# A change to a kernel

A Trainium2 kernel in raw Bass. Each change is traced through the code before it is run; then its result is given, and at the end why.

## The inputs

From the reference program:

~~~python
D_MODEL = 1024
BATCH = 1
SEQ = 256
DEPTH = 2
HEAD_DIM = 64
ATTN_SCALE = HEAD_DIM ** -0.5
SWA_HEADS = D_MODEL // 128
SWA_KV_HEADS = SWA_HEADS // 4
SWA_GROUP = SWA_HEADS // SWA_KV_HEADS
SWA_WINDOW = 128
SWA_BLOCK = 128
SC_WIDTH = D_MODEL // 2
SC_KSIZE = 3
MOBA_HEADS = D_MODEL // 128
MOBA_BLOCK = 256
MOBA_TOPK = 3
MOBA_QCHUNK = 32
N_ALIBI_HEADS = SWA_HEADS + MOBA_HEADS
FFN_HIDDEN = -(-8 * D_MODEL // (3 * 256)) * 256
ALPHA = (2 * DEPTH) ** 0.25
BETA = (8 * DEPTH) ** -0.25
LN_EPS = 1e-5
A_Q = SWA_HEADS * HEAD_DIM
A_KV = SWA_KV_HEADS * HEAD_DIM
C_QKV = MOBA_HEADS * HEAD_DIM
PROJ_SIZES = (A_Q, A_KV, A_KV,
              SC_WIDTH, SC_WIDTH, SC_WIDTH,
              C_QKV, C_QKV, C_QKV,
              D_MODEL, D_MODEL, D_MODEL)
PROJ_SPLITS = tuple(int(s) for s in np.cumsum(PROJ_SIZES)[:-1])
PROJ_WIDTH = int(sum(PROJ_SIZES))
CTX_LEN = 256
GRID_W = 64
EPS = 1e-6
HALF = 0.5
D_FF = 2816
N_ADA = 9
CONV_CH = 384
CONV_K = 31
N_HEADS = 8
def setup_inputs(seed=0):
    out = dict(first_inputs(seed))
    for name, value in second_inputs(seed + 1).items():
        if name != "x":
            out[name + "_2"] = value
    return out
def setup_inputs(seed=0):
    import zlib
    import numpy as np
    out = dict(_drawn_inputs(seed))
    spreads = {}
    factors = {'attn_sinks': 8.0,
     'ctx_2': 4.66,
     'g_ffn1_2': 8.0,
     'g_mix_2': 8.0,
     'b_dw_2': 32.433,
     'ln_g_conv_2': 46.503,
     'ln_b_conv_2': 51.507,
     'b_pw_conv_2': 32.049,
     'g_qnorm_2': 8.0,
     'w_uq_2': 2.749,
     'g_kvnorm_2': 8.0,
     'b_fourier_2': 31.445,
     'b_bgate_2': 24.105,
     'g_ffn2_2': 8.0,
     'g_final_2': 7.764}
    for name, (base, spread) in spreads.items():
        noise = np.random.default_rng([zlib.crc32(name.encode()), seed]).standard_normal(out[name].shape)
        drawn = base * np.exp(spread * noise) if base else spread * noise
        out[name] = jnp.asarray(drawn.astype(out[name].dtype))
    for name, factor in factors.items():
        out[name] = (out[name] * factor).astype(out[name].dtype)
    return out
~~~

## The kernel

This version passes the check below. Parts that the changes do not touch are left out, as marked.

~~~python
from contextlib import ExitStack
import numpy as np
import concourse.bass as bass
from concourse import mybir
ALU = mybir.AluOpType
ACT = mybir.ActivationFunctionType
F32 = mybir.dt.float32
F32R = mybir.dt.float32r
AX_X = mybir.AxisListType.X
P = 128
L = 2
D = 1024
DT = D // P
S = 256
QT = S // P
HD = 64
H = 8
FF = 2816
# ... lines 19 to 26 stand in the diff
SLOTS = 4
AHEAD = 3
SLOT = 8 * P
NADA = 9
CT = 3
# ... lines 32 to 34 left out
QK = HD + ROPE
QLT, KVT = 3, 2
# ... lines 37 to 63 left out
class Plan:
    def __init__(self):
        self.start, self.count, self.kt, self.offset = {}, {}, [], []
        at = 0
# ... lines 68 to 74 left out
        self.ada, at, loads = {}, 0, [0] * 4
# ... lines 76 to 86 left out
    def freed(self, u):
        return u // SLOTS
class Tally:
    def __init__(self, eng, sem):
        self.eng, self.sem, self.n, self.per, self.it = eng, sem, 0, 0, 0
    def add(self, ins, k=1):
        ins.then_inc(self.sem, k)
        self.n += k
        return ins
    def wait(self, k=0):
        self.n += k
        self.eng.wait_ge(self.sem, self.n + self.per * self.it)
    def enter(self, it, per):
        self.it, self.per, self.at = it, per, self.n
# ... lines 101 to 111 left out
        for t, per in tallies:
            t.enter(i, per)
        body(i)
        for t, _ in tallies:
            t.leave(iters)
def columns(parts):
    out, at = {}, 0
    for name, n in parts:
        out[name] = (at, n)
        at += n
    return out, at
PAR1, NPAR1 = columns([("ln1_g", L * DT), ("ln1_b", L * DT), ("ln2_g", L * DT), ("ln2_b", L * DT),
                       ("conv_w", L * 3 * 4), ("sinks", L * H * QT)])
PAR2, NPAR2 = columns([("g_ffn1", L * DT), ("g_mix", L * DT), ("g_ffn2", L * DT), ("w_dw", L * TAPS * CT),
                       ("b_dw", L * CT), ("ln_g", L * CT), ("ln_b", L * CT), ("b_pw", L * DT),
# ... lines 127 to 133 stand in the diff
    plan = Plan()
    U = plan.start
    T2 = 2 * S
    with ExitStack() as ctx:
        def sem(name):
            return ctx.enter_context(nc.semaphore(name))
        def sb(where, name, shape, dt=F32):
            return where.enter_context(nc.sbuf_tensor(name, shape, dt))
# ... lines 142 to 152 left out
        small = sb(ctx, "small", [P, 5, H * QT])
        smallc = sb(ctx, "smallc", [P, 3, H * QT])
        ident, ones = cst0[:, 0:P], cst0[:, P:2 * P]
        ln_eps, rms_eps = cst0[:, 2 * P:2 * P + 1], cst0[:, 2 * P + 1:2 * P + 2]
        one = ExitStack()
        gates = sb(one, "gates", [P, 24, S])
        qa = sb(one, "qa", [P, 4, S])
        ka = sb(one, "ka", [P, S])
        va = sb(one, "va", [P, QT, P])
        qc = sb(one, "qc", [P, 4, S])
        kc = sb(one, "kc", [P, 4, S])
        vc = sb(one, "vc", [P, QT, 4 * P])
        bbb = sb(one, "bbb", [P, 12, S])
        x1 = sb(one, "x1", [P, DT, S])
        x1hi = sb(one, "x1hi", [P, DT, S], F32R)
        x1lo = sb(one, "x1lo", [P, DT, S], F32R)
        y1hi = sb(one, "y1hi", [P, 12, S], F32R)
        y1lo = sb(one, "y1lo", [P, 12, S], F32R)
        lg = sb(one, "lg", [P, 2 * H, S])
# ... lines 172 to 182 stand in the diff
        yhi = sb(two, "yhi", [P, 9, T2], F32R)
        ylo = sb(two, "ylo", [P, 9, T2], F32R)
        big1 = sb(two, "big1", [P, DT, T2])
        big2 = sb(two, "big2", [P, DT, T2])
# ... lines 187 to 208 left out
        banks = [ctx.enter_context(nc.psum_tensor(f"bank{b}", [P, 512], F32)) for b in range(SLOTS)]
        aux = ctx.enter_context(nc.psum_tensor("aux", [P, 4, 512], F32))
        banks += [aux[:, b, :] for b in range(4)]
        def p1(name, l, n):
            at, _ = PAR1[name]
            return par1[:, at + l * n:at + (l + 1) * n]
        def p2(name, l, n):
            at, _ = PAR2[name]
# ... lines 217 to 223 stand in the diff
        s_low = sem("unit_low_ready")
        s_used = sem("unit_used")
        s_free = [sem(f"bank_read{s}") for s in range(SLOTS)]
        s_ada_land = [sem(f"ada_landed{s}") for s in range(4)]
# ... lines 228 to 230 left out
        s_const = sem("constants_landed")
# ... lines 232 to 238 left out
        s_sread = sem("scores_read")
        s_prob = sem("probs_ready")
        s_outv = sem("out_ready")
        s_aval = sem("act_value_ready")
        s_mid = sem("first_block_out")
        s_ahi = sem("act_high_ready")
        s_sq = sem("squares_ready")
        s_nsq = sem("norm_squares_ready")
        s_aop = sem("act_operand_ready")
        s_pt = sem("turned_probs_ready")
        s_stat = sem("sum_ready")
        s_mean = sem("token_value_ready")
# ... lines 251 to 256 stand in the diff
        s_csq = sem("conv_squares_ready")
        s_cdev = sem("conv_deviation_ready")
        s_cmean = sem("conv_mean_ready")
        s_cvar = sem("conv_variance_ready")
# ... lines 261 to 268 left out
        def after(u):
            return s_free[u % SLOTS], plan.freed(u) + 1
# ... lines 271 to 274 left out
        def _(sp):
            def load(u, it=0, per=0):
# ... lines 277 to 283 left out
                sp.dma_start(raw[:, u % SLOTS, 0:n], src.rearrange("(p n) -> p n", p=P)).then_inc(s_land[u % SLOTS], 16)
            def run(u0, n, per):
                iters = n // per
                if iters > 1:
                    with sp.Fori(0, iters - 1) as i:
                        for j in range(per):
                            load(u0 + j, i, per)
                for u in range(u0 + max(iters - 1, 0) * per, u0 + n):
                    load(u)
            load(0)
            load(1)
            sp.dma_start(x1[:, :, :], xT.rearrange("p (t s) -> p t s", t=DT)).then_inc(s_x, 16)
            for u in range(2, SLOTS):
                load(u)
# ... lines 298 to 311 stand in the diff
            for m in range(DT):
                sp.wait_ge(s_outv, m + 1)
                sp.dma_start(out[:, m * S:(m + 1) * S], big1[:, m, S:T2]).then_inc(s_out, 16)
            sp.wait_ge(s_out, 16 * DT)
        @block.gpsimd
        def _(pool):
            free = {"up00": ("merge0", 23), "up10": ("merge1", 23), "fup100": ("down12", 7),
                    "fup200": ("bout0", 0), "fup110": ("fdown202", 7)}
            pool.wait_ge(s_used, SLOTS)
            pool.dma_start(cs[:, :, :], c_d.rearrange("p (s d) -> p s d", s=2)).then_inc(s_c, 16)
            for name, (first, per, _, _) in plan.ada.items():
                if name in free:
                    stage, j = free[name]
                    pool.wait_ge(*after(U[stage] + j))
                if name == "fup100":
                    pool.wait_ge(s_mid, DT)
                def load(r, i):
                    n = P * D
                    at = (first + r) * n
                    src = w_ada[at:at + n] if i is None else w_ada[bass.ds(per * n * i + at, n)]
                    to = ring(name)[r]
# ... lines 333 to 343 left out
        def _(act):
            val, stat, turned, head = (Tally(act, s) for s in (s_val, s_stat, s_turned, s_head))
            sc = nc.scalar
            def high(u, it=0, per=0):
                if u >= plan.units:
                    return
                act.wait_ge(s_land[u % SLOTS], 16 * (u // SLOTS + 1) + 16 * (per // SLOTS) * it)
                if u >= SLOTS:
                    act.wait_ge(s_used, u - SLOTS + 1 + per * it)
                n = plan.kt[u] * P
                sc.copy(whi[:, u % SLOTS, 0:n], raw[:, u % SLOTS, 0:n]).then_inc(s_high, 1)
            def stream(u0, n, per, evac, tallies=()):
                iters = n // per
                def body(i):
                    for j in range(per):
                        evac(j, i)
                        high(u0 + j + AHEAD, i, per)
                repeat(act, iters - 1, body, tallies)
                for j in range(per):
                    evac(j, iters - 1)
                    high(u0 + n - per + j + AHEAD)
            def done(u0, j, i, per):
                act.wait_ge(s_used, u0 + j + per * i + 1)
            def bank(u0, j):
                return banks[(u0 + j) % SLOTS]
            def read(u0, j):
                return s_free[(u0 + j) % SLOTS]
            high(0)
            high(1)
            act.wait_ge(s_x, 16)
            for m in range(DT):
# ... lines 375 to 399 stand in the diff
                def evac(j, i):
                    k = j // 2
                    if j % 2 == 0:
                        done(u0, j, i, 4)
                        sc.activation(sg(k)[:, c0:c1], bank(u0, j)[:, c0:c1], ACT.Silu).then_inc(read(u0, j), 1)
                    else:
                        act.wait_ge(*after_at(u0, j, i, 4))
                        sc.copy(ht[:, 2 * i + k, c0:c1], hid(k)[:, c0:c1]).then_inc(s_ahi, 1)
                stream(u0, plan.count[f"{stage}{c}"], 4, evac)
            def norm1(g, b, last):
                sc.preload_act_table(ACT.Sqrt)
                for m in range(0, DT, 2):
                    val.wait(1)
                    sc.activation(lg[:, m:m + 2, :], x1[:, m:m + 2, :], ACT.Square).then_inc(s_nsq, 1)
                stat.wait(1)
                sc.activation(tok[:, 1, 0:QT], aux[:, 0:QT, 0], ACT.Sqrt, bias=ln_eps, scale=1.0 / D).then_inc(s_aval, 1)
                for m in range(DT):
# ... lines 417 to 419 left out
                    if last:
                        sc.activation(h[:, m, S:T2], lg[:, m, :], ACT.Identity, bias=bm, scale=gm).then_inc(s_mid, 1)
                    else:
                        sc.activation(x1hi[:, m, :], lg[:, m, :], ACT.Identity, bias=bm, scale=gm)
                        sc.activation(x1[:, m, :], lg[:, m, :], ACT.Identity, bias=bm, scale=gm).then_inc(s_ahi, 1)
            for l in range(L):
# ... lines 426 to 428 left out
                for j in range(18):
                    high(u0 + j + AHEAD)
                    done(u0, j, 0, 0)
                    if j == 5:
                        sc.copy(va[:, :, :], bank(u0, j)[:, 0:S].rearrange("p (t c) -> p t c", t=QT)
                                ).then_inc(read(u0, j), 1)
                    elif j >= 14:
                        t, first = j % 2, j - j % 2
                        sc.copy(vc[:, t, (first - 14) * P:(first - 12) * P],
                                bank(u0, first)[:, t * S:(t + 1) * S]).then_inc(read(u0, first + 1 - t), 1)
# ... lines 439 to 470 stand in the diff
                for c, n in enumerate(CHUNKS):
                    hidden(f"up{l}", c, 0, S, lambda k: lg[:, k, :], lambda k: lg[:, 2 + k, :], y1hi)
                    stream(U[f"down{l}{c}"], 8, 4, lambda j, i: None)
                norm1(p1("ln2_g", l, DT), p1("ln2_b", l, DT), l == L - 1)
            act.wait_ge(s_mid, DT)
            def square(m, c0, u0):
                if u0:
                    act.wait_ge(*after(u0 + m))
# ... lines 479 to 484 left out
            def norm2(l, which, c0, ready):
# ... lines 486 to 489 left out
                sc.activation(tok[:, 1, c0 // P:4], aux[:, c0 // P:4, 0], ACT.Sqrt, bias=rms_eps,
                              scale=1.0 / D).then_inc(s_aval, 1)
                if which is None:
                    return
                for m in range(DT):
                    val.wait(1)
                    for s in range(c0 // S, 2):
                        cols = slice(s * S, (s + 1) * S)
                        ins = sc.activation(uhi[:, m, cols], big1[:, m, cols], ACT.Identity,
                                            bias=mods(l, 3 * which)[:, m, s:s + 1])
# ... lines 500 to 507 left out
            def attention2(l, s):
# ... lines 509 to 511 left out
                def exp(n):
                    val.wait(1)
                    sc.activation(pp[:, n % 2, 0:nk], score_bank[n % 3][:, 0:nk], ACT.Exp, bias=small[:, 1, n:n + 1],
                                  scale=QK ** -0.5, accum_out=small[:, 2, n:n + 1]).then_inc(s_aval, 1)
# ... lines 516 to 638 left out
        def _(dve):
# ... lines 640 to 642 left out
            def low(u, it=0, per=0):
                if u >= plan.units:
                    return
                dve.wait_ge(s_high, u + 1 + per * it)
                n = plan.kt[u] * P
                ve.tensor_tensor(wlo[:, u % SLOTS, 0:n], raw[:, u % SLOTS, 0:n],
                                 whi[:, u % SLOTS, 0:n].bitcast(F32), ALU.subtract).then_inc(s_low, 1)
            def stream(u0, n, per, evac, tallies=()):
                iters = n // per
                def body(i):
                    for j in range(per):
                        evac(j, i)
                        low(u0 + j + AHEAD, i, per)
                repeat(dve, iters - 1, body, tallies)
                for j in range(per):
                    evac(j, iters - 1)
                    low(u0 + n - per + j + AHEAD)
            def done(u0, j, i, per):
                dve.wait_ge(s_used, u0 + j + per * i + 1)
            def bank(u0, j):
                return banks[(u0 + j) % SLOTS]
            def read(u0, j):
                return s_free[(u0 + j) % SLOTS]
            def rest(dst, src, hi):
                ve.tensor_tensor(dst, src, hi.bitcast(F32), ALU.subtract).then_inc(s_split, 1)
            def chained(ins):
                step.add(ins)
                step.wait()
            nothing = lambda j, i: None
# ... lines 672 to 678 left out
            def ada(name, j, i):
                first, per, loads, before = plan.ada[name]
                for o in range(2 * per):
# ... lines 682 to 686 left out
                    if o == 0 and not (isinstance(i, int) and before + i == 0):
                        dve.wait_ge(s_ada_mod, i + before)
                    if not (isinstance(i, int) and first + o + i == 0):
                        dve.wait_ge(s_ada_sum, 2 * per * i + (2 * first + o))
                    out_ = waste2 if name[0] == "f" else waste1
                    ve.tensor_tensor_reduce(out_, ring(name)[r],
                                            cs[:, s, :].rearrange("p (a b) -> p a b", a=out_.shape[1]), 1.0, 0.0,
                                            ALU.mult, ALU.add, sums[:, o:o + 1]).then_inc(s_ada_sum, 1)
                if j == 3:
                    dve.wait_ge(s_ada_sum, 2 * per * i + 2 * (first + per))
                    ve.tensor_tensor(
                        mod[:, :, :, :].rearrange("p l t s -> p (l t) s")[:, bass.ds(per * i + first, per), :],
# ... lines 699 to 741 stand in the diff
                    step.add(ve.tensor_tensor(bbb[:, 0:4, :], bbb[:, 0:4, :], bbb[:, 8:12, :], ALU.mult))
                elif part < 4:
                    w = p1("conv_w", l, 12)
                    step.wait()
                    k, d = 3 - part, part - 1
                    for j in range(4):
                        wk = w[:, 4 * k + j:4 * k + j + 1]
                        if d == 0:
                            ins = ve.tensor_scalar(bbb[:, 8 + j, :], bbb[:, j, :], wk, None, ALU.mult)
                        else:
                            ins = ve.scalar_tensor_tensor(bbb[:, 8 + j, d:S], bbb[:, j, 0:S - d], wk,
                                                          bbb[:, 8 + j, d:S], ALU.mult, ALU.add)
                        step.add(ins)
                elif part == 4:
                    step.wait()
                    ve.tensor_tensor(bbb[:, 8:12, :], bbb[:, 8:12, :], bbb[:, 4:8, :], ALU.mult).then_inc(s_val, 1)
                else:
                    ahi.wait(1)
                    rest(y1lo[:, 4:8, :], bbb[:, 8:12, :], y1hi[:, 4:8, :])
# ... lines 761 to 800 left out
            def residual1(u0, first, last=True):
                def evac(j, i):
                    done(u0, j, i, 4)
                    m = 4 * i + j
                    if first:
                        ins = ve.scalar_tensor_tensor(x1[:, m, :], x1[:, m, :], ALPHA, bank(u0, j)[:, 0:S],
                                                      ALU.mult, ALU.add)
                    else:
                        ins = ve.tensor_tensor(x1[:, m, :], x1[:, m, :], bank(u0, j)[:, 0:S], ALU.add)
                    ins.then_inc(read(u0, j), 1)
                    if last and m:
                        dve.wait_ge(*after(u0 + m))
                        if m > 1:
                            step.wait()
                        ins = ve.tensor_tensor(xsum, x1[:, 0, :] if m == 1 else xsum, x1[:, m, :], ALU.add)
                        if m < DT - 1:
                            step.add(ins)
                        else:
                            ins.then_inc(s_dop, 1)
                stream(u0, 8, 4, evac)
# ... lines 821 to 851 stand in the diff
                    if br == 2:
                        dve.wait_ge(*after_at(u0, j, i, 12))
                        mg = lg[:, 3 + (j // 3) % 2, :]
                        chained(ve.tensor_tensor(lg[:, 0, :], lg[:, 0, :], lg[:, 1, :], ALU.add))
                        ve.tensor_tensor(mg, lg[:, 0, :], lg[:, 2, :], ALU.add).then_inc(s_val, 1)
                        ahi.wait(1)
# ... lines 858 to 866 left out
            def norm2(l, which, c0):
# ... lines 868 to 887 left out
                for m in range(DT + 2):
                    if m < DT:
                        for s, cols in halves:
                            ins = ve.scalar_tensor_tensor(big1[:, m, cols], h[:, m, cols], scl[:, which, m, s:s + 1],
# ... lines 892 to 1105 left out
        def _(pe):
            te = nc.tensor
            split, sq, dop, aop, prob, pt = (Tally(pe, s) for s in (s_split, s_sq, s_dop, s_aop, s_prob, s_pt))
            def two_units(u, hi, lo, c0, c1, late=8):
# ... lines 1110 to 1114 left out
                def products(v, k):
                    w, s, out_ = slice(k * P, (k + 1) * P), v % SLOTS, banks[v % SLOTS][:, c0:c1]
# ... lines 1117 to 1122 left out
                for k in range(n - late):
                    split.wait(1)
# ... lines 1125 to 1128 left out
                for k in range(max(n - late, 0), n):
                    split.wait(1)
                    products(u, k)
                    products(u + 1, k)
            def by_token(src, t0, t1):
                dop.wait(1)
                for t in range(t0, t1):
                    ins = te.matmul(banks[4 + t][:, 0:1], src[:, t * P:(t + 1) * P], ones[:, 0:1],
                                    start=True, stop=True)
                ins.then_inc(s_stat, 1)
            def spread(bank_, diagonal):
                dop.wait(1)
                te.matmul(bank_, ones, diagonal, start=True, stop=True).then_inc(s_mean, 1)
            def unit(u0, j, i, per, hi, lo, c0, c1):
                u = u0 + j
                pe.wait_ge(s_low, u + 1 + per * i)
                if plan.freed(u):
                    pe.wait_ge(s_free[u % SLOTS], plan.freed(u) + per // SLOTS * i)
                out_ = banks[u % SLOTS][:, c0:c1]
                for k in range(plan.kt[u]):
                    w = slice(k * P, (k + 1) * P)
                    te.matmul(out_, whi[:, u % SLOTS, w], hi(k)[:, c0:c1], start=k == 0, stop=False)
                    te.matmul(out_, whi[:, u % SLOTS, w], lo(k)[:, c0:c1], start=False, stop=False)
                    ins = te.matmul(out_, wlo[:, u % SLOTS, w], hi(k)[:, c0:c1], start=False,
                                    stop=k == plan.kt[u] - 1)
                ins.then_inc(s_used, 1)
            def units_v(u, n, hi, lo, tt):
                for v in range(u, u + n):
                    pe.wait_ge(s_low, v + 1)
                    pe.wait_ge(s_free[v % SLOTS], plan.freed(v))
                s = slice(u % SLOTS, u % SLOTS + n)
                assert s.stop <= SLOTS
                for t in range(tt):
                    at = t * n * P
                    out_ = banks[(u + at // 512) % SLOTS][:, at % 512:at % 512 + n * P]
# ... lines 1164 to 1171 left out
            def stream(u0, n, per, hi, lo, c0, c1, ready=False, late=8):
                iters = n // per
                first = 0
                if ready:
                    two_units(u0, lambda k: hi(0, k), lambda k: lo(0, k), c0, c1, late)
                    for j in range(2, per):
                        unit(u0, j, 0, 0, lambda k: hi(j, k), lambda k: lo(j, k), c0, c1)
                    first = 1
                def body(i):
                    for j in range(per):
                        unit(u0 + first * per, j, i, per, lambda k: hi(j, k), lambda k: lo(j, k), c0, c1)
# ... lines 1183 to 1224 stand in the diff
                spread(banks[7][:, 0:S], rs1)
            for l in range(L):
                u0 = U[f"qkv{l}"]
                hi_, lo_ = (lambda k: x1hi[:, k, :]), (lambda k: x1lo[:, k, :])
                two_units(u0, hi_, lo_, 0, S)
                for j in range(2, 18):
                    if j == 5:
                        units_v(u0 + j, 1, hi_, lo_, QT)
                    elif j >= 14:
                        if j % 2 == 0:
# ... lines 1235 to 1253 stand in the diff
                norm1()
                for c, n in enumerate(CHUNKS):
                    stream(U[f"up{l}{c}"], 2 * n, 4, x1h, x1l, 0, S, ready=c == 0)
                    stream(U[f"down{l}{c}"], 8, 4, tile(y1hi), tile(y1lo), 0, S, ready=True, late=1)
# ... lines 1258 to 1268 left out
            def attention2(l, s):
# ... lines 1270 to 1272 left out
                def scores(n):
                    hh, qt = n // QT, n % QT
# ... lines 1275 to 1279 left out
                def turn_(n):
                    prob.wait(1)
                    for k in range(nk // P):
                        ins = te.transpose(banks[6 + n % 2][:, k * P:(k + 1) * P], pp[:, n % 2, k * P:(k + 1) * P], ident)
                    ins.then_inc(s_turned, 1)
                def outputs(n):
                    pt.wait(1)
                    hh, qt = n // QT, n % QT
                    if n % 4 == 0 and n >= 8:
                        split.wait(1)
                    r = slice(HD * (hh % 2), HD * (hh % 2) + HD)
                    for k in range(nk // P):
                        ins = te.matmul(banks[hh // 2 % 2][r, qt * P:(qt + 1) * P], vt[:, k, hh * HD:(hh + 1) * HD],
                                        pp[:, 2 + n % 2, k * P:(k + 1) * P], start=k == 0, stop=k == nk // P - 1)
                    if n % 4 == 3:
                        ins.then_inc(s_head, 1)
# ... lines 1296 to 1387 left out
def tiles(w, cols=P):
# ... lines 1389 to 1393 left out
def weight_stream(a):
    out = []
    for l in range(L):
# ... lines 1397 to 1399 left out
        br = [tiles(a[f"w_branch_{x}"][l]) for x in "abc"]
# ... lines 1401 to 1403 left out
    for l in range(L):
        for f in "12":
            if f == "2":
# ... lines 1407 to 1415 left out
                br = [tiles(a[x][l]) for x in ("w_pw_conv_2", "w_o_mla_2", "w_fourier_2")]
# ... lines 1417 to 1427 left out
def constants():
    c0 = np.zeros((P, NCST0), np.float32)
    c0[:, 0:P] = np.eye(P)
    c0[:, P:2 * P] = 1.0
    c0[:, 2 * P], c0[:, 2 * P + 1] = LN_EPS, EPS
# ... lines 1433 to 1441 stand in the diff
    ar, ac = (t // 64)[:, None] * inv, (t % 64)[:, None] * inv
    ang = np.concatenate([ar, ar, ac, ac], 1).T
    sign = np.where(np.arange(ROPE) % ax < ax // 2, -1.0, 1.0)[:, None]
    c2 = np.zeros((P, NCST2), np.float32)
# ... lines 1446 to 1452 left out
def layouts(a):
# ... lines 1454 to 1456 left out
    sinks = np.broadcast_to(a["attn_sinks"].reshape(1, L, H, 1), (P, L, H, QT)).reshape(P, -1)
# ... lines 1458 to 1462 left out
    c0, c1, c2, dft = constants()
# ... lines 1464 to 1480 left out
~~~

## The check

Each version is built for the chip and then run in the instruction-level simulator with its race detector on. The run must end, and the outputs must be finite and agree with the reference within bounds. A version can fail by a data race, a semaphore race, a deadlock, NaN or inf, wrong values, a read of memory that it has not written, or a refusal by the build. The simulator fills memory that was never written with NaN and refuses most reads of bytes that still belong to an earlier tile. The race detector takes semaphore waits and drains, with what follows from them, as order. Queue order serves between TensorE's matmuls and transposes, except in the row-tile case below; on another engine it does not order a compute instruction's write after an earlier compute instruction's read, whatever the distance. It also counts as data races, when nothing orders them, two engines on one PSUM bank and 32-partition quadrant, reads included; two matmuls from different row tiles of one tiling mode into one bank and quadrant; and two Pool instructions in which different Q7 cores both read or both write the same 16 partitions, the cores being counted from each operand's start partition. A wait on an engine's compute instruction covers its earlier compute instructions. Most reads of SBUF or PSUM bytes last written under another tensor's name are refused, padding included.

## Change 1, to the kernel above

~~~diff
--- before.py
+++ after.py
@@ -19,8 +19,12 @@
 FT = FF // P
 CHUNKS = [8, 8, FT - 16]
 ALPHA = (2 * L) ** 0.25
-CONV_AT = 2
-SCORES_AT = [8, 10, 12, 14, 16, 18, 20, 22]
+BESIDE_UNITS = 36
+GROUP = 4
+GROUP_AT = [0, 7, 14, 21]
+CONV_AT = {12: 0, 13: 1, 19: 2, 20: 3, 26: 4, 28: 5}
+CONV_HIGH_AT = 27
+TRI = 3 * P
 LN_AT = [6, 8]
 LN_EPS = 1e-5
 EPS = 1e-6
@@ -127,7 +131,7 @@
                        ("g_qnorm", L * QLT), ("g_kvnorm", L * KVT), ("b_four", L * DT),
                        ("b_bgate", L * 3 * DT), ("g_final", DT), ("b_ada", L * NADA * DT)])
 CST0, NCST0 = columns([("ident", P), ("ones", P), ("eps", 2)])
-CST1, NCST1 = columns([("dist_a", QT * S), ("dist_c", QT * S)])
+CST1, NCST1 = columns([("dist_a", TRI), ("dist_c", TRI)])
 CST2, NCST2 = columns([("cos", S), ("sin", S)])
 DFT, NDFT = columns([("chan", 2 * P), ("tok", QT * 2 * S)])
 def program(nc, xT, ctxT, w_stream, w_ada, c_d, par1_d, par2_d, cst0_d, cst1_d, cst2_d, dft_d, out):
@@ -172,11 +176,9 @@
         pt1 = sb(one, "pt1", [P, 2, QT * S])
         par1 = sb(one, "par1", [P, NPAR1])
         cst1 = sb(one, "cst1", [P, NCST1])
+        peak = sb(one, "peak", [P, 2 * H, 3])
         one.close()
-        with ExitStack() as place:
-            sb(place, "lgc_ahead", [P, 24 * S + 4 * S + S + QT * P + 2 * 4 * S + QT * 4 * P + 12 * S + DT * S])
-            lgc = sb(place, "lgc", [P, 2 * H, S])
-        logits = {"a": lg, "c": lgc}
+        logits = lg[:, :, :].rearrange("p a b -> p (a b)")
         two = ExitStack()
         uhi = sb(two, "uhi", [P, DT, T2], F32R)
         ulo = sb(two, "ulo", [P, DT, T2], F32R)
@@ -217,7 +219,14 @@
             return par2[:, at + l * n:at + (l + 1) * n]
         def mods(l, n):
             return mod[:, l, n * DT:(n + 1) * DT, :]
-        dist = {k: cst1[:, CST1[f"dist_{k}"][0]:CST1[f"dist_{k}"][0] + QT * S] for k in "ac"}
+        dist = {k: cst1[:, CST1[f"dist_{k}"][0]:CST1[f"dist_{k}"][0] + TRI] for k in "ac"}
+        def kind_of(g):
+            return "ac"[g // 2], small if g < 2 else smallc
+        def logit_cols(g, k):
+            at = (GROUP * (g % 2) + k) * 2 * S
+            return slice(at, at + TRI)
+        def in_group(i, first, n=GROUP):
+            return [(g, i - at - first) for g, at in enumerate(GROUP_AT) if 0 <= i - at - first < n]
         cos, sin = cst2[HD:QK, 0:S], cst2[HD:QK, S:2 * S]
         s_land = [sem(f"unit_landed{s}") for s in range(SLOTS)]
         s_high = sem("unit_high_ready")
@@ -251,6 +260,7 @@
         s_score = sem("scores_ready")
         s_turned = sem("probs_turned")
         s_head = sem("heads_ready")
+        s_gate = sem("gates_ready")
         s_conv = sem("convolved")
         s_centred = sem("conv_centred")
         s_scaled = sem("conv_scaled")
@@ -298,14 +308,16 @@
             for name, n in plan.count.items():
                 per = 12 if name.startswith("bm") else SLOTS
                 first = SLOTS if U[name] == 0 else 0
-                run(U[name] + first, n - first, per)
                 if name == "qkv0":
+                    run(U[name] + first, 6, per)
+                    first += 6
                     sp.dma_start(par1[:, :], par1_d).then_inc(s_const, 16)
                     sp.dma_start(cst0[:, :], cst0_d).then_inc(s_const, 16)
                     sp.dma_start(cst1[:, :], cst1_d).then_inc(s_const, 16)
                     sp.dma_start(cst2[:, :], cst2_d).then_inc(s_const, 16)
                     sp.dma_start(par2[:, :], par2_d).then_inc(s_const, 16)
                     sp.dma_start(h[:, :, 0:S], ctxT.rearrange("p (t s) -> p t s", t=DT)).then_inc(s_const, 16)
+                run(U[name] + first, n - first, per)
                 if name.startswith("mix"):
                     sp.wait_ge(s_used, U[name] + 1)
                     sp.dma_start(dft[:, 0:NDFT], dft_d).then_inc(s_dft, 16)
@@ -375,25 +387,35 @@
                 sc.copy(x1hi[:, m, :], x1[:, m, :]).then_inc(s_ahi, 1)
             for u in range(2, AHEAD):
                 high(u)
-            def exp1(kind, h0):
-                sm = small if kind == "a" else smallc
-                lo = logits[kind]
-                val.wait(1)
-                for n in range(QT * h0, QT * (h0 + 4)):
-                    sc.activation(lo[:, n, :], lo[:, n, :], ACT.Exp, bias=sm[:, 1, n:n + 1],
-                                  scale=HD ** -0.5, accum_out=sm[:, 2, n:n + 1]).then_inc(s_aval, 1)
-                if kind == "a" and h0:
-                    sc.activation(small[:, 3, :], small[:, 4, :], ACT.Exp).then_inc(s_aval, 1)
-            def outputs1(y0):
-                for n in range(H + 1):
-                    if n < H:
-                        turned.wait(1)
-                        b = banks[6 + n % 2]
-                        sc.copy(pt1[:, n % 2, 0:S], b[:, 0:S])
-                        sc.copy(pt1[:, n % 2, S + P:2 * S], b[:, S + P:2 * S]).then_inc(s_pt, 1)
-                    if n >= 1 and n % 2 == 0:
-                        head.wait(1)
-                        sc.copy(y1hi[:, y0 + n // 2 - 1, :], banks[n // 2 - 1][:, 0:S]).then_inc(s_ahi, 1)
+            def exp1(g, k):
+                kind, sm = kind_of(g)
+                if k == 0:
+                    val.wait(1)
+                at, n = logit_cols(g, k).start, QT * (GROUP * (g % 2) + k)
+                for qt, cols in enumerate((slice(at, at + P), slice(at + P, at + TRI))):
+                    sc.activation(logits[:, cols], logits[:, cols], ACT.Exp, bias=sm[:, 1, n + qt:n + qt + 1],
+                                  scale=HD ** -0.5, accum_out=sm[:, 2, n + qt:n + qt + 1]).then_inc(s_aval, 1)
+                if kind == "a" and k == GROUP - 1:
+                    r = slice(n + QT - QT * GROUP, n + QT)
+                    sc.activation(small[:, 3, r], small[:, 4, r], ACT.Exp).then_inc(s_aval, 1)
+            def turned1(k):
+                turned.wait(1)
+                sc.copy(pt1[:, k % 2, 0:TRI], banks[6 + k % 2][:, 0:TRI]).then_inc(s_pt, 1)
+            def high1(g, half):
+                head.wait(1)
+                j = 2 * (g % 2) + half
+                sc.copy(y1hi[:, (0, 8)[g // 2] + j, :], banks[j][:, S:2 * S]).then_inc(s_ahi, 1)
+            def attend1(i):
+                for g, k in in_group(i, 10):
+                    turned1(k)
+                for first, half in ((13, 0), (15, 1)):
+                    for g, _ in in_group(i, first, 1):
+                        high1(g, half)
+                if i == CONV_HIGH_AT:
+                    val.wait(1)
+                    sc.copy(y1hi[:, 4:8, :], bbb[:, 8:12, :]).then_inc(s_ahi, 1)
+                for g, k in in_group(i, 5):
+                    exp1(g, k)
             def hidden(stage, c, c0, c1, sg, hid, ht):
                 u0 = U[f"{stage}{c}"]
                 sc.preload_act_table(ACT.Silu)
@@ -439,32 +461,30 @@
                     else:
                         sc.copy(dst[j], bank(u0, j)[:, 0:S]).then_inc(read(u0, j), 1)
                 u1 = U[f"bbb{l}"]
-                def evac_b(j, i):
-                    done(u1, j, i, 4)
-                    sc.copy(bbb[:, 4 * i + j, :], bank(u1, j)[:, 0:S]).then_inc(read(u1, j), 1)
-                stream(u1, 12, 4, evac_b)
-                u2 = U[f"gate{l}"]
                 if l == 0:
                     act.wait_ge(s_const, 6 * 16)
                     act.wait_ge(s_c, 16)
                     sc.activation(cs[:, :, :], cs[:, :, :], ACT.Silu).then_inc(s_aval, 1)
-                for j in range(24):
-                    high(u2 + j + AHEAD)
-                    done(u2, j, 0, 0)
-                    sc.activation(gates[:, j, :], bank(u2, j)[:, 0:S], ACT.Sigmoid).then_inc(read(u2, j), 1)
-                    if j == CONV_AT + 10:
-                        val.wait(1)
-                        sc.copy(y1hi[:, 4:8, :], bbb[:, 8:12, :]).then_inc(s_ahi, 1)
                 sc.preload_act_table(ACT.Exp)
-                for kind in "ac":
-                    exp1(kind, 0)
-                    exp1(kind, 4)
-                outputs1(0)
-                outputs1(8)
+                for i in range(BESIDE_UNITS):
+                    high(u1 + i + AHEAD)
+                    done(u1, i, 0, 0)
+                    to = bbb[:, i, :] if i < 12 else gates[:, i - 12, :]
+                    sc.copy(to, bank(u1, i)[:, 0:S]).then_inc(read(u1, i), 1)
+                    attend1(i)
+                attend1(BESIDE_UNITS)
+                sc.preload_act_table(ACT.Sigmoid)
+                def gate_rows(i):
+                    for br in range(3):
+                        t = slice(br * DT + 4 * i, br * DT + 4 * i + 4)
+                        sc.activation(gates[:, t, :], gates[:, t, :], ACT.Sigmoid).then_inc(s_gate, 1)
+                gate_rows(0)
                 def evac_m(j, i):
                     if j % 3 == 2:
                         val.wait(1)
                         sc.copy(x1hi[:, 4 * i + j // 3, :], lg[:, 3 + (j // 3) % 2, :]).then_inc(s_ahi, 1)
+                    if j == 5 and isinstance(i, int) and i == 0:
+                        gate_rows(1)
                 stream(U[f"merge{l}"], 24, 12, evac_m, [(val, 4)])
                 stream(U[f"out{l}"], 8, 4, lambda j, i: None)
                 norm1(p1("ln1_g", l, DT), p1("ln1_b", l, DT), False)
@@ -699,43 +719,65 @@
                         sums[:, 0:2 * per].rearrange("p (t s) -> p t s", s=2),
                         par2[:, bass.ds(per * i + (first + PAR2["b_ada"][0]), per)].unsqueeze(2)
                         .to_broadcast([P, per, 2]), ALU.add).then_inc(s_ada_mod, 1)
-            def logits1(kind, hh):
-                sm, lo = (small if kind == "a" else smallc), logits[kind]
+            def logits1(l, g, k):
+                kind, sm = kind_of(g)
+                hh = GROUP * (g % 2) + k
                 score.wait(1)
+                if g >= 2:
+                    dve.wait_ge(s_turned, 2 * H * l + GROUP * (g - 2) + k + 1)
                 slope = SLOPES[hh if kind == "a" else H + hh]
-                chained(ve.scalar_tensor_tensor(
-                    lo[:, 2 * hh:2 * hh + 2, :], dist[kind].rearrange("p (t s) -> p t s", t=2), -slope * HD ** 0.5,
-                    banks[4 + hh % 2][:, :].rearrange("p (t s) -> p t s", t=2), ALU.mult, ALU.add))
-                ve.tensor_reduce(sm[:, 0, 2 * hh:2 * hh + 2], lo[:, 2 * hh:2 * hh + 2, :], AX_X,
+                cols = logit_cols(g, k)
+                chained(ve.scalar_tensor_tensor(logits[:, cols], dist[kind], -slope * HD ** 0.5,
+                                                banks[4 + hh % 2][:, 0:TRI], ALU.mult, ALU.add))
+                ve.tensor_reduce(peak[:, GROUP * g + k, :], logits[:, cols].rearrange("p (b c) -> p b c", b=3), AX_X,
                                  ALU.max).then_inc(s_sread, 1)
-            def biases1(kind, l, h0):
-                sread[0] += 4
-                dve.wait_ge(s_sread, sread[0])
-                r = slice(QT * h0, QT * (h0 + 4))
+            def biases1(l, g):
+                kind, sm = kind_of(g)
+                dve.wait_ge(s_sread, 2 * H * l + GROUP * (g + 1))
+                r = slice(QT * GROUP * (g % 2), QT * GROUP * (g % 2 + 1))
+                top = sm[:, 0, r].rearrange("p (h q) -> p h q", q=QT)
+                pk = peak[:, GROUP * g:GROUP * (g + 1), :]
                 if kind == "a":
                     sinks = p1("sinks", l, H * QT)[:, r]
-                    chained(ve.tensor_scalar(small[:, 3, r], sinks, HD ** 0.5, None, ALU.mult))
+                    step.add(ve.tensor_scalar(small[:, 3, r], sinks, HD ** 0.5, None, ALU.mult))
+                step.add(ve.tensor_scalar(top[:, :, 0], pk[:, :, 0], 1.0, None, ALU.mult))
+                chained(ve.tensor_tensor(top[:, :, 1], pk[:, :, 1], pk[:, :, 2], ALU.max))
+                if kind == "a":
                     chained(ve.tensor_tensor(small[:, 0, r], small[:, 0, r], small[:, 3, r], ALU.max))
                     chained(ve.tensor_scalar(small[:, 1, r], small[:, 0, r], -HD ** -0.5, None, ALU.mult))
                     ve.tensor_tensor(small[:, 4, r], sinks, small[:, 1, r], ALU.add).then_inc(s_val, 1)
                 else:
                     ve.tensor_scalar(smallc[:, 1, r], smallc[:, 0, r], -HD ** -0.5, None, ALU.mult).then_inc(s_val, 1)
-            def scale1(kind):
-                sm, lo = (small if kind == "a" else smallc), logits[kind]
-                aval.wait(H * QT)
-                if kind == "a":
-                    aval.wait(1)
-                    chained(ve.tensor_tensor(small[:, 2, :], small[:, 2, :], small[:, 3, :], ALU.add))
-                chained(ve.reciprocal(sm[:, 2, :], sm[:, 2, :]))
-                for hh in range(H):
-                    for n in (2 * hh, 2 * hh + 1):
-                        ins = ve.tensor_scalar(lo[:, n, :], lo[:, n, :], sm[:, 2, n:n + 1], None, ALU.mult)
-                    ins.then_inc(s_prob, 1)
-            def outputs1(y0):
-                for j in range(H // 2):
-                    ahi.wait(1)
-                    rest(y1lo[:, y0 + j, :], banks[j][:, 0:S], y1hi[:, y0 + j, :])
-            sread = [0]
+            def scale1(g, k):
+                kind, sm = kind_of(g)
+                if k == 0:
+                    r = slice(QT * GROUP * (g % 2), QT * GROUP * (g % 2 + 1))
+                    aval.wait(QT * GROUP)
+                    if kind == "a":
+                        aval.wait(1)
+                        chained(ve.tensor_tensor(small[:, 2, r], small[:, 2, r], small[:, 3, r], ALU.add))
+                    chained(ve.reciprocal(sm[:, 2, r], sm[:, 2, r]))
+                at, n = logit_cols(g, k).start, QT * (GROUP * (g % 2) + k)
+                for qt, cols in enumerate((slice(at, at + P), slice(at + P, at + TRI))):
+                    ins = ve.tensor_scalar(logits[:, cols], logits[:, cols], sm[:, 2, n + qt:n + qt + 1], None, ALU.mult)
+                ins.then_inc(s_prob, 1)
+            def low1(g, half):
+                ahi.wait(1)
+                j = 2 * (g % 2) + half
+                t = (0, 8)[g // 2] + j
+                rest(y1lo[:, t, :], banks[j][:, S:2 * S], y1hi[:, t, :])
+            def attend1(l, i):
+                for g, k in in_group(i, 9):
+                    scale1(g, k)
+                for g, k in in_group(i, 0):
+                    logits1(l, g, k)
+                for g, _ in in_group(i, 4, 1):
+                    biases1(l, g)
+                for first, half in ((13, 0), (15, 1)):
+                    for g, _ in in_group(i, first, 1):
+                        low1(g, half)
+                if i in CONV_AT:
+                    short_conv(l, CONV_AT[i])
             def short_conv(l, part):
                 if part == 0:
                     dve.wait_ge(*after(U[f"bbb{l}"] + 11))
@@ -821,31 +863,18 @@
             for l in range(L):
                 for u in range(U[f"qkv{l}"], U[f"qkv{l}"] + 18):
                     low(u + AHEAD)
-                stream(U[f"bbb{l}"], 12, 4, nothing)
                 if l == 0:
                     dve.wait_ge(s_const, 6 * 16)
                     aval.wait(1)
-                for j in range(24):
-                    low(U[f"gate{l}"] + j + AHEAD)
-                    if j in range(CONV_AT, CONV_AT + 10, 2):
-                        short_conv(l, (j - CONV_AT) // 2)
-                    if j == CONV_AT + 11:
-                        short_conv(l, 5)
-                    if j in SCORES_AT:
-                        logits1("a", SCORES_AT.index(j))
-                biases1("a", l, 0)
-                biases1("a", l, 4)
-                for h0 in (0, 4):
-                    for hh in range(h0, h0 + 4):
-                        logits1("c", hh)
-                    biases1("c", l, h0)
-                scale1("a")
-                scale1("c")
-                outputs1(0)
-                outputs1(8)
+                for i in range(BESIDE_UNITS):
+                    low(U[f"bbb{l}"] + i + AHEAD)
+                    attend1(l, i)
+                attend1(l, BESIDE_UNITS)
                 u0 = U[f"merge{l}"]
                 def evac_m(j, i):
                     br, m = j % 3, 4 * i + j // 3
+                    if j < 3:
+                        dve.wait_ge(s_gate, 6 * l + 3 * i + j + 1)
                     done(u0, j, i, 12)
                     ve.tensor_tensor(lg[:, br, :], gates[:, br * DT + m, :], bank(u0, j)[:, 0:S],
                                      ALU.mult).then_inc(read(u0, j), 1)
@@ -1183,42 +1212,44 @@
                 repeat(pe, iters - first, body, [])
             tile = lambda t: (lambda j, k: t[:, k, :])
             x1h, x1l = tile(x1hi), tile(x1lo)
-            def scores1(kind, heads, before):
-                for hh in heads:
-                    if before + hh >= 2:
-                        pe.wait_ge(s_sread, before + hh - 1)
-                    g, j = (hh // 4, hh % 4) if kind == "a" else (hh % 2, hh // 2)
-                    q, k = (qa, ka[:, :]) if kind == "a" else (qc, kc[:, hh // 2, :])
-                    r = slice(HD * g, HD * g + HD)
-                    for qt in range(QT):
-                        ins = te.matmul(banks[4 + hh % 2][:, qt * S:(qt + 1) * S], q[r, j, qt * P:(qt + 1) * P],
-                                        k[r, :], start=True, stop=True)
-                    ins.then_inc(s_score, 1)
-            def outputs1(kind, v):
-                lo = logits[kind]
-                def turn_(hh):
-                    prob.wait(1)
-                    b = banks[6 + hh % 2]
-                    te.transpose(b[:, 0:P], lo[:, 2 * hh, 0:P], ident)
-                    te.transpose(b[:, P:S], lo[:, 2 * hh + 1, 0:P], ident)
-                    te.transpose(b[:, S + P:2 * S], lo[:, 2 * hh + 1, P:S], ident).then_inc(s_turned, 1)
-                def outputs(hh):
-                    pt.wait(1)
-                    if kind == "c" and hh % 2 == 0:
-                        split.wait(1)
-                    c = hh // 4 if kind == "a" else hh
-                    r = slice(HD * (hh % 2), HD * (hh % 2) + HD)
-                    b = banks[hh // 2]
-                    te.matmul(b[r, 0:S], v[:, 0, c * HD:(c + 1) * HD], pt1[:, hh % 2, 0:S], start=True, stop=False)
-                    ins = te.matmul(b[r, P:S], v[:, 1, c * HD:(c + 1) * HD], pt1[:, hh % 2, S + P:2 * S],
-                                    start=False, stop=True)
-                    if hh % 2:
-                        ins.then_inc(s_head, 1)
-                for hh in range(H + 1):
-                    if hh < H:
-                        turn_(hh)
-                    if hh:
-                        outputs(hh - 1)
+            def scores1(l, g, k):
+                kind, _ = kind_of(g)
+                hh, n = GROUP * (g % 2) + k, 2 * H * l + GROUP * g + k
+                if n >= 2:
+                    pe.wait_ge(s_sread, n - 1)
+                half, j = (hh // 4, hh % 4) if kind == "a" else (hh % 2, hh // 2)
+                q, keys = (qa, ka[:, :]) if kind == "a" else (qc, kc[:, hh // 2, :])
+                r = slice(HD * half, HD * half + HD)
+                b = banks[4 + hh % 2]
+                te.matmul(b[:, 0:P], q[r, j, 0:P], keys[r, 0:P], start=True, stop=True)
+                te.matmul(b[:, P:TRI], q[r, j, P:S], keys[r, :], start=True, stop=True).then_inc(s_score, 1)
+            def turn1(g, k):
+                prob.wait(1)
+                b, at = banks[6 + k % 2], logit_cols(g, k).start
+                for t in range(3):
+                    ins = te.transpose(b[:, t * P:(t + 1) * P], logits[:, at + t * P:at + (t + 1) * P], ident)
+                ins.then_inc(s_turned, 1)
+            def outputs1(g, k):
+                kind, _ = kind_of(g)
+                hh = GROUP * (g % 2) + k
+                pt.wait(1)
+                if kind == "c" and hh % 2 == 0:
+                    split.wait(1)
+                c, v = (hh // 4, va) if kind == "a" else (hh, vc)
+                r = slice(HD * (hh % 2), HD * (hh % 2) + HD)
+                b = banks[hh // 2]
+                te.matmul(b[r, S:2 * S], v[:, 0, c * HD:(c + 1) * HD], pt1[:, k % 2, 0:S], start=True, stop=False)
+                ins = te.matmul(b[r, S + P:2 * S], v[:, 1, c * HD:(c + 1) * HD], pt1[:, k % 2, S:TRI],
+                                start=False, stop=True)
+                if hh % 2:
+                    ins.then_inc(s_head, 1)
+            def attend1(l, i):
+                for g, k in in_group(i, 0):
+                    scores1(l, g, k)
+                for g, k in in_group(i, 10):
+                    turn1(g, k)
+                for g, k in in_group(i, 11):
+                    outputs1(g, k)
             def norm1():
                 spread(banks[6][:, 0:S], xsum)
                 by_token(lg[:, 0, :], 0, QT)
@@ -1235,19 +1266,15 @@
                             units_v(u0 + j, 2, hi_, lo_, QT)
                     else:
                         unit(u0, j, 0, 0, hi_, lo_, 0, S)
-                stream(U[f"bbb{l}"], 12, 4, x1h, x1l, 0, S)
-                for j in range(24):
-                    unit(U[f"gate{l}"], j, 0, 0, hi_, lo_, 0, S)
-                    if j + 1 in SCORES_AT:
+                for i in range(BESIDE_UNITS):
+                    unit(U[f"bbb{l}"], i, 0, 0, hi_, lo_, 0, S)
+                    if i == 0:
+                        pe.wait_ge(*after(U[f"qkv{l}"] + 13))
+                        pe.wait_ge(s_const, 6 * 16)
+                    if i == 8:
                         pe.wait_ge(*after(U[f"qkv{l}"] + 17))
-                        scores1("a", [SCORES_AT.index(j + 1)], 2 * H * l)
-                pe.wait_ge(*after(U[f"gate{l}"] + 23))
-                pe.wait_ge(s_const, 6 * 16)
-                scores1("c", range(H), 2 * H * l + H)
-                split.wait(1)
-                outputs1("a", va)
-                outputs1("c", vc)
-                split.wait(4)
+                    attend1(l, i)
+                split.wait(5)
                 stream(U[f"merge{l}"], 24, 12, lambda j, k: y1hi[:, 4 * (j % 3) + k, :],
                        lambda j, k: y1lo[:, 4 * (j % 3) + k, :], 0, S)
                 stream(U[f"out{l}"], 8, 4, x1h, x1l, 0, S, ready=True, late=1)
@@ -1433,9 +1460,9 @@
     q = (np.arange(QT)[None, :, None] * P + np.arange(P)[:, None, None])
     d = (q - np.arange(S)[None, None, :]).astype(np.float64)
     far = 1e30
-    da = np.where((d >= 0) & (d < 128), d, far).reshape(P, -1)
-    dc = np.where(d >= 0, d, far).reshape(P, -1)
-    c1 = np.concatenate([da, dc], 1).astype(np.float32)
+    da = np.where((d >= 0) & (d < 128), d, far)
+    dc = np.where(d >= 0, d, far)
+    c1 = np.concatenate([x for y in (da, dc) for x in (y[:, 0, 0:P], y[:, 1, :])], 1).astype(np.float32)
     ax = ROPE // 2
     t = np.arange(S)
     inv = 1.0 / (10000.0 ** (np.arange(ax // 2) * 2.0 / ax))
~~~

### Trace

1. The diff, hunk by hunk.
   - Constants: BESIDE_UNITS 36, GROUP_AT 0/7/14/21, a CONV_AT map, and TRI = 384.
   - cst1 narrows to two tables of 384 columns.
   - `peak` [P,16,3] is added, `lgc` goes, and both head kinds use one flat `logits` view of lg.
   - Helpers `kind_of`, `logit_cols` and `in_group` are added, with the new semaphore s_gate.
   - The SP constant loads move to after six more unit loads.
   - ACT: `exp1`, `turned1`, `high1` and `attend1` are interleaved with 36 evacuations. Gates are copied raw and Sigmoid is applied later.
   - DVE: `logits1`, `biases1`, `scale1`, `low1`, `attend1` and a merge wait on s_gate.
   - PE: scores go to banks 4/5, turns to 6/7, and outputs to banks 0..3 columns S:2S, all between units that write banks 0..3 columns 0:S.
   - Host: the distance tables are packed into three blocks.

2. Packing and space. `y[:, 0, 0:P]` and `y[:, 1, :]` give 128 + 256 = 384 columns, equal to TRI. `logit_cols` starts at head*512 for head 0..7. The last head ends at 3584 + 384 = 3968, inside lg's 16*256 = 4096. `peak` costs 192 bytes per partition, while cst1 falls from 1024 to 768 columns and lgc is gone. This closes.

3. Constants. PE at i=0 waits `s_const, 6 * 16` before scores. SP loads units 4..9 and then the constants. Later unit loads sit behind them in issue, but the constant DMAs need nothing from unit 18. No cycle appears in the printed lines. DVE and ACT also wait 6*16 before use.

4. Counts on the tallies.
   - s_sread: 16 per layer. `biases1` waits 16l + 4(g+1), and `scores1` waits n-1 for n>=2, which frees bank 4 or 5 from the read two heads back.
   - s_split: the attention part makes 8 `low1` increments plus one for conv. PE waits once at c heads 0, 2, 4 and 6 (4), then 5. The total is 9.
   - s_ahi order: ACT gives high1 at i = 13, 15, 20, 22, 27, conv at 27, then 29, 34 and 36. DVE takes low1 at 27, conv part 5 at 28 and low1 at 29. The order agrees.
   - s_val: group 3's bias is made at DVE step 25 and taken at ACT step 26. Conv part 4 is made at 26 and taken at 27. The order agrees.
   - s_gate: 3 per gate_rows, 6 per layer. Merge waits 6l+3i+j+1. This closes.

5. Reuse of logits by kind c. Group 2, head 0 writes columns 0:384, formerly group 0's. `dve.wait_ge(s_turned, 2 * H * l + GROUP * (g - 2) + k + 1)` waits until PE has transposed them, and that follows exp and scale. This closes.

6. Does an attention output write a bank that ACT is still evacuating? The qkv stage holds 18 units, so bbb0 starts at unit 18, and step i uses bank (18+i)%4. `outputs1(g,k)` runs at i = at+11+k after `pt.wait(1)`. The matching increment is in ACT step at+10+k, after ACT's copy of unit at+10+k. So every unit through the previous step has been read, but not the unit of the same step. For g=0 the same-step banks are 1, 2, 3, 0 against output banks 0, 0, 1, 1, so they differ. For g=1, at=7, they are 0, 1, 2, 3 against 2, 2, 3, 3. At k=3, i=21, both are bank 3.

7. Following i=21. PE runs unit 39 into `banks[3][:, 0:S]`, whose `ins.then_inc(s_used, 1)` lets ACT read all 128 partitions of bank 3. PE then does scores1(3,0), with s_sread>=11, a DVE event of an earlier step. It goes on to outputs1(1,3): pt value 8, given in ACT step 20. Its matmul writes `b[r, S:2 * S]` of bank 3 on partitions 64..127. Nothing orders ACT's copy of unit 39 before that write. The columns differ but the bank and quadrants are the same, and the Trainium skill's PSUM page says disjoint columns of one bank and quadrant still collide.

8. The converse: does a unit write a bank while `high1` or `low1` reads its upper half? Take g=0, half 0. Head 1's output ends at PE step 12 in bank 0 and gives s_head. ACT step 13 runs `turned1(3)`, then `head.wait(1)` and `sc.copy(y1hi[...], banks[j][:, S:2 * S])` with j=0. DVE step 13 waits for that and reads `banks[j][:, S:2 * S]` in `rest`.

9. PE at i=14 is unit 32, bank 0. Its waits are `s_low` >= 33 and `s_free[0]` >= 8. The eighth free on bank 0 comes from unit 28, evacuated at ACT step 10. `low(32)` is issued at DVE step 11, before low1 at step 13, on high(32) of ACT step 11.

10. Might the PE waits before unit 32 cover the high1 read? PE step 13 has turn1(0,3), which waits on prob from DVE step 12, and outputs1(0,2), which waits on pt value 3 from ACT step 12. high1 lies in ACT step 13 after turned1(3), and that pt value is awaited only at PE step 14 after the unit. Even that value precedes high1. So unit 32's matmuls into bank 0, all quadrants, are unordered with both the ACT copy and the DVE subtract of bank 0. The write columns 0:S leave the data itself intact, but the bank and quadrants are shared. This is followed to a failure.

11. Accumulation bits. `start=True` in outputs1 clears the bank's bits for two quadrants. PE starts complete in program order, and each unit's group is closed before outputs begin. A unit between head 0 and head 1 only matters if a group stays open, and each head closes its own pair. Unit 32's start clears bits after head 1 finished. No wrong sum comes from this.

12. Row tiles. Scores for kind a use partitions 0..63 for both groups' heads under one half (hh//4), alternating banks 4/5, and s_sread orders the reuse. Kind c alternates halves, but adjacent heads go to different banks. The two matmuls of one head share a row tile. This closes.

13. Ranking. Nothing found stops the build or deadlocks before step 13 of the first layer. The earliest fault is the PSUM bank 0 conflict between unit 32 and high1/low1, where the graph of waits has no path on any schedule. The bank 3 conflict at i=21 is a second instance. The values would likely be right on paper, but the detector should report a data race.

Verdict before the run: it fails with a data race (chance of passing: 4 in 100).

### Result

The version failed with a data race.

~~~text
PsumBankConflict: PSUM bank conflict (core 0): Activation READ(bank0) and the earlier PE WRITE(bank0) both use PSUM bank 0, partitions 0-31, and nothing orders them: the earlier instruction is PE instruction #841 and engine Activation is only synchronized with PE instructions through #824.
Prior Instruction I-14554 :  PE Matmult out=[dt.float32@bank0_set:[[512, 128], [1, 256]]] in=[dt.float32r@x1hi_set+1024:[[2048, 128], [1, 256]], dt.float32r@wlo_set+512:[[4096, 128], [1, 128]]] start_tensor_calc=False stop_tensor_calc=False tile_size=(128, 128) tile_position=(0, 0) 
Current Instruction I-3098 : ACT TensorCopy wait:S[heads_ready]>=1 out=[dt.float32r@y1hi_set:[[3072, 128], [1, 256]]] in=[dt.float32@bank0_set+256:[[512, 128], [1, 256]]]  update:S[act_high_ready]++1
~~~

## Trying a fix

Steps 8 to 10 found it: Activation's `high1` read, waiting for `heads_ready` >= 1, meets PE instruction #841, a matmul of unit 32 into bank 0, while Activation is synchronized only through #824. Step 7's unit 39 is the same slip. A repair needs order both ways between outputs and units, with bank choices that leave time for it, in both layers.

~~~diff
--- before.py
+++ after.py
@@ -26,4 +26,5 @@
 CONV_HIGH_AT = 27
 TRI = 3 * P
+SPLIT_AT = [14, 16, 21, 23, 28, 29, 30, 35]
 LN_AT = [6, 8]
 LN_EPS = 1e-5
@@ -228,4 +229,6 @@
         def in_group(i, first, n=GROUP):
             return [(g, i - at - first) for g, at in enumerate(GROUP_AT) if 0 <= i - at - first < n]
+        def head_bank(l, g, half):
+            return banks[(U[f"bbb{l}"] + GROUP_AT[g] + 10 + 2 * half) % SLOTS]
         cos, sin = cst2[HD:QK, 0:S], cst2[HD:QK, S:2 * S]
         s_land = [sem(f"unit_landed{s}") for s in range(SLOTS)]
@@ -402,14 +405,14 @@
                 turned.wait(1)
                 sc.copy(pt1[:, k % 2, 0:TRI], banks[6 + k % 2][:, 0:TRI]).then_inc(s_pt, 1)
-            def high1(g, half):
+            def high1(l, g, half):
                 head.wait(1)
                 j = 2 * (g % 2) + half
-                sc.copy(y1hi[:, (0, 8)[g // 2] + j, :], banks[j][:, S:2 * S]).then_inc(s_ahi, 1)
-            def attend1(i):
+                sc.copy(y1hi[:, (0, 8)[g // 2] + j, :], head_bank(l, g, half)[:, S:2 * S]).then_inc(s_ahi, 1)
+            def attend1(l, i):
                 for g, k in in_group(i, 10):
                     turned1(k)
                 for first, half in ((13, 0), (15, 1)):
                     for g, _ in in_group(i, first, 1):
-                        high1(g, half)
+                        high1(l, g, half)
                 if i == CONV_HIGH_AT:
                     val.wait(1)
@@ -472,6 +475,6 @@
                     to = bbb[:, i, :] if i < 12 else gates[:, i - 12, :]
                     sc.copy(to, bank(u1, i)[:, 0:S]).then_inc(read(u1, i), 1)
-                    attend1(i)
-                attend1(BESIDE_UNITS)
+                    attend1(l, i)
+                attend1(l, BESIDE_UNITS)
                 sc.preload_act_table(ACT.Sigmoid)
                 def gate_rows(i):
@@ -762,9 +765,9 @@
                     ins = ve.tensor_scalar(logits[:, cols], logits[:, cols], sm[:, 2, n + qt:n + qt + 1], None, ALU.mult)
                 ins.then_inc(s_prob, 1)
-            def low1(g, half):
+            def low1(l, g, half):
                 ahi.wait(1)
                 j = 2 * (g % 2) + half
                 t = (0, 8)[g // 2] + j
-                rest(y1lo[:, t, :], banks[j][:, S:2 * S], y1hi[:, t, :])
+                rest(y1lo[:, t, :], head_bank(l, g, half)[:, S:2 * S], y1hi[:, t, :])
             def attend1(l, i):
                 for g, k in in_group(i, 9):
@@ -776,5 +779,5 @@
                 for first, half in ((13, 0), (15, 1)):
                     for g, _ in in_group(i, first, 1):
-                        low1(g, half)
+                        low1(l, g, half)
                 if i in CONV_AT:
                     short_conv(l, CONV_AT[i])
@@ -1230,13 +1233,11 @@
                     ins = te.transpose(b[:, t * P:(t + 1) * P], logits[:, at + t * P:at + (t + 1) * P], ident)
                 ins.then_inc(s_turned, 1)
-            def outputs1(g, k):
+            def outputs1(l, g, k):
                 kind, _ = kind_of(g)
                 hh = GROUP * (g % 2) + k
                 pt.wait(1)
-                if kind == "c" and hh % 2 == 0:
-                    split.wait(1)
                 c, v = (hh // 4, va) if kind == "a" else (hh, vc)
                 r = slice(HD * (hh % 2), HD * (hh % 2) + HD)
-                b = banks[hh // 2]
+                b = head_bank(l, g, k // 2)
                 te.matmul(b[r, S:2 * S], v[:, 0, c * HD:(c + 1) * HD], pt1[:, k % 2, 0:S], start=True, stop=False)
                 ins = te.matmul(b[r, S + P:2 * S], v[:, 1, c * HD:(c + 1) * HD], pt1[:, k % 2, S:TRI],
@@ -1250,5 +1251,5 @@
                     turn1(g, k)
                 for g, k in in_group(i, 11):
-                    outputs1(g, k)
+                    outputs1(l, g, k)
             def norm1():
                 spread(banks[6][:, 0:S], xsum)
@@ -1268,4 +1269,6 @@
                         unit(u0, j, 0, 0, hi_, lo_, 0, S)
                 for i in range(BESIDE_UNITS):
+                    if i in SPLIT_AT:
+                        split.wait(1)
                     unit(U[f"bbb{l}"], i, 0, 0, hi_, lo_, 0, S)
                     if i == 0:
@@ -1275,5 +1278,5 @@
                         pe.wait_ge(*after(U[f"qkv{l}"] + 17))
                     attend1(l, i)
-                split.wait(5)
+                split.wait(1)
                 stream(U[f"merge{l}"], 24, 12, lambda j, k: y1hi[:, 4 * (j % 3) + k, :],
                        lambda j, k: y1lo[:, 4 * (j % 3) + k, :], 0, S)
~~~

Each pair now uses the bank of the unit before its first output. The pt wait covers that unit's copy, and the bank's next unit comes three steps after the first output, behind `low1` through `s_split`. Eight loop waits plus one match the nine increments, conv at 29 included. Each loop wait needs only the previous step of the other engines, so no cycle appears. Left-out aliasing of the phases, or another hidden race, remains the main risk. Chance of passing: 73 in 100.

The patched version passed the check.

The run confirms that the banks from `head_bank`, the moved `split` waits and their count pass together, with no cycle; the patched version was not run on a chip. This cures the fault. It gives up overlap: at eight units PE waits for the previous DVE step, at 29 only to keep the count of `s_split`. Bank choice and waits were not tested apart. The interleaving of change 1 stays.

## Why change 1 failed

Two engines may not touch one PSUM bank and 32-partition quadrant without order between them, whatever the columns. The rule comes from the check and the Trainium skill's PSUM page.

The original kernel ran its outputs only after `after(U[f"gate{l}"] + 23)`, with `split.wait(4)` before merge.

The page measures such overlaps as error 1004 with wrong reads, so a chip run is exposed when they coincide (not run).

The trace in hindsight. Steps 8 to 10 decided it. Their numbers recount: free 8 from unit 28, pt 3 from ACT step 12.

Step 12 is false where it says kind a scores "use partitions 0..63 for both groups' heads". With `hh // 4`, heads 0 to 3 use 0..63 and heads 4 to 7 use 64..127; the reuse of banks 4 and 5 stays ordered by `s_sread`.

The bank 3 fault of step 7 (unit 39 against head 7) recounts, but no run shows it. The patched version lacks it: in layer 0 head 7's bank is 1, while unit 39 stays in bank 3. Its pass settles the doubts on counts, packing and cycles for the simulator only.

To carry over. When attention outputs are interleaved with a rotating stream of units, list for each step which PSUM bank and quadrant every engine touches, whatever the columns. Require a wait from the last reader of a head's half to the next unit in that bank, and from a unit's evacuation to the next head output there.
